# A change to a kernel

A Trainium2 kernel in raw Bass for eight cores. Each change is traced through the code before it is run; then its result is given, and at the end why.

## The inputs

From the reference program:

~~~python
D_MODEL = 1024
BATCH = 2
SEQ = 8192
DEPTH = 1
GRID_W = 64
CTX_LEN = 256
HEAD_DIM = 64
N_Q_HEADS = 8
N_KV_HEADS = 2
GQA_GROUP = N_Q_HEADS // N_KV_HEADS
WINDOW = 128
BLOCK = 128
ROPE_BASE = 10000.0
ROPE_PAIRS = HEAD_DIM // 4
N_GMLP_GROUPS = 8
GMLP_GROUP_DIM = 64
GMLP_WIDTH = N_GMLP_GROUPS * GMLP_GROUP_DIM
CHUNK = 128
FFN_HIDDEN = ((8 * D_MODEL // 3 + 255) // 256) * 256
Q_W = N_Q_HEADS * HEAD_DIM
KV_W = N_KV_HEADS * HEAD_DIM
IN_SPLITS = (Q_W, Q_W + KV_W, Q_W + 2 * KV_W, Q_W + 2 * KV_W + GMLP_WIDTH,
             Q_W + 2 * KV_W + 2 * GMLP_WIDTH, Q_W + 2 * KV_W + 2 * GMLP_WIDTH + D_MODEL)
IN_W = Q_W + 2 * KV_W + 2 * GMLP_WIDTH + 2 * D_MODEL
LN_EPS = 1e-5
NEG_INF = -1e30
DEEPNORM_ALPHA = (2 * DEPTH) ** 0.25
DEEPNORM_BETA = (8 * DEPTH) ** -0.25
kernel_name = 'hybrid_window_gqa_gmlp_dit_block'
def setup_inputs(seed: int = 0) -> dict:
    key = jax.random.key(seed)
    ks = jax.random.split(key, 21)
    f32 = jnp.float32
    def nrm(k, shape, s):
        return jax.random.normal(k, shape, f32) * s
    return {
        'x': nrm(ks[0], (BATCH, SEQ, D_MODEL), 1.0),
        'c': nrm(ks[1], (BATCH, D_MODEL), 1.0),
        'ctx': nrm(ks[2], (BATCH, CTX_LEN, D_MODEL), 1.0),
        'c_ctx': nrm(ks[3], (D_MODEL,), 1.0),
        'w_ada': nrm(ks[4], (DEPTH, D_MODEL, 6 * D_MODEL), 0.5 * D_MODEL ** -0.5),
        'b_ada': nrm(ks[5], (DEPTH, 6 * D_MODEL), 0.02),
        'w_in': nrm(ks[6], (DEPTH, D_MODEL, IN_W), D_MODEL ** -0.5),
        'attn_sink': nrm(ks[7], (DEPTH, N_Q_HEADS), 0.5),
        'gmlp_ln_g': 1.0 + nrm(ks[8], (DEPTH, GMLP_WIDTH), 0.02),
        'gmlp_ln_b': nrm(ks[9], (DEPTH, GMLP_WIDTH), 0.02),
        'w_spatial': nrm(ks[10], (DEPTH, N_GMLP_GROUPS, CHUNK, CHUNK), CHUNK ** -0.5),
        'b_spatial': 1.0 + nrm(ks[11], (DEPTH, N_GMLP_GROUPS, CHUNK), 0.02),
        'w_branch_a': nrm(ks[12], (DEPTH, Q_W, D_MODEL), Q_W ** -0.5),
        'w_branch_b': nrm(ks[13], (DEPTH, GMLP_WIDTH, D_MODEL), GMLP_WIDTH ** -0.5),
        'w_out': nrm(ks[14], (DEPTH, D_MODEL, D_MODEL), DEEPNORM_BETA * D_MODEL ** -0.5),
        'ln1_g': 1.0 + nrm(ks[15], (DEPTH, D_MODEL), 0.02),
        'ln1_b': nrm(ks[16], (DEPTH, D_MODEL), 0.02),
        'w_ffn_in': nrm(ks[17], (DEPTH, D_MODEL, 2 * FFN_HIDDEN), D_MODEL ** -0.5),
        'w_ffn_out': nrm(ks[18], (DEPTH, FFN_HIDDEN, D_MODEL), DEEPNORM_BETA * FFN_HIDDEN ** -0.5),
        'ln2_g': 1.0 + nrm(ks[19], (DEPTH, D_MODEL), 0.02),
        'ln2_b': nrm(ks[20], (DEPTH, D_MODEL), 0.02),
    }
~~~

## The kernel

This version passes the check below. Parts that the changes do not touch are left out, as marked.

~~~python
import numpy as np
from contextlib import ExitStack
import concourse.bass as bass
import concourse.mybir as mybir
from concourse.bass_utils import run_bass_kernel_spmd
F32 = mybir.dt.float32
BF16 = mybir.dt.bfloat16
AF = mybir.ActivationFunctionType
ALU = mybir.AluOpType
NCORES = 8
D = 1024
T = 2048
NT = 16
TH = 2304
NTH = 18
CTX = 256
FFH = 2816
NF = 22
FG = 2
NR = NF // FG
# ... lines 21 to 23 left out
SEQ = 8192
# ... lines 25 to 35 stand in the diff
        self.sem = es.enter_context(nc.semaphore(name))
# ... lines 37 to 39 left out
    def mark(self, step, by=1):
        self.value += by
        self.table[step] = self.value
        return self.sem, by
    def upto(self, step):
        return self.sem, (self.table[step] if self.final else 1)
# ... lines 46 to 51 left out
def running_order():
# ... lines 53 to 59 stand in the diff
    def due(lag, *what):
        queue.append((clock[0] + lag, len(plan), what))
    def flush(until=None):
        while queue:
            first = min(queue, key=lambda q: q[0])
            if until is not None and first[0] > until:
                return
            queue.remove(first)
            step(*first[2])
    def main(*what):
        step(*what)
        clock[0] += 0.87 * len(SETS[what[1]]) if what[0] == 'dn' else cost[what[0]]
        flush(clock[0])
# ... lines 73 to 81 stand in the diff
            main('turn', first, n, c, bank)
            step('mod', first, n, c, bank, 'dve' if split and c % 2 else 'act')
    def norms(*ns):
        for n in ns:
            step('norm', n, stat())
    step('constants')
    for n in range(4):
        step('x_in', n)
    step('wada0_in', 0), step('ident_in'), step('wada0_in', 1)
    step('wu_in', 0), step('wu_in', 1)
# ... lines 92 to 110 stand in the diff
    step('ada0', 2), step('warm', 2)
    step('part', 0, 0), step('part', 0, 1)
    step('turn', 0, 4, 2, 6), step('turn', 0, 4, 3, 7)
    step('ada0', 3), step('warm', 3)
    step('mod', 0, 4, 2, 6, 'act'), step('mod', 0, 4, 3, 7, 'dve')
    step('part', 0, 2), step('part', 0, 3)
    for m in range(4):
# ... lines 118 to 130 stand in the diff
    for m in range(5):
        step('part', 3, m)
    for m in range(4):
# ... lines 134 to 176 stand in the diff
        main('unit_u', m, 2, acc())
        if m:
            step('x_in', 15 + m)
    for t in range(8, 12):
# ... lines 181 to 196 stand in the diff
            turns(16, 2, range(4 * m - 8, 4 * m - 4))
# ... lines 198 to 223 stand in the diff
            main('ada', 3 + j, 5)
            if j < 3:
                step('ada_in', 5 + j)
# ... lines 227 to 233 stand in the diff
        i, g = FIRST_PASS[n]
        for x in range(2):
# ... lines 236 to 241 stand in the diff
        ada[0] += 1
        main('ada', k, 5)
        if k + 2 < 16:
            step('ada_in', k + 2)
    def fill_late(j, i):
        n = j - 4
        if i < 2:
            main('gate', *FIRST_PASS[n], i, units(), n % 3)
# ... lines 250 to 290 stand in the diff
        i, g = FIRST_PASS[n]
# ... lines 292 to 309 stand in the diff
        if t + 2 < NT:
            step('xres_in', t + 2)
        step('n1', t, stat())
        due(4.4 * slow, 'n1_scale', t, plan[-1][2])
        due(6.0 * slow, 'n1_affine', t)
        s = stat()
        due(13.0 * slow, 'n2', t, s)
# ... lines 317 to 322 stand in the diff
        for x in range(2):
            main('gate', i, g, x, c1(), (16 + u) % 3)
        for x in range(2):
# ... lines 326 to 344 stand in the diff
        main('gu', i, tg, fi, gu(), gu(), sg())
# ... lines 346 to 358 stand in the diff
                unit(i, tg, fi)
            if i:
                tile(8 + tg, late, 1.3)
    at = {(0, 0): 10, (0, 2): 11, (0, 4): 12, (0, 6): 13, (0, 7): 14, (1, 1): 15}
    flip = 0
    for n, rounds in enumerate(SETS):
        half = rounds[0] // NR
        nxt = SETS[n + 1] if n + 1 < len(SETS) else ()
        fill = [(i, tg, fi) for i in nxt for tg in (2 * (i // NR), 2 * (i // NR) + 1) for fi in range(FG)]
        per = -(-len(fill) // 8)
        last = rounds[-1] % NR == NR - 1
# ... lines 370 to 410 left out
def program(table):
    nc = bass.Bass("TRN2", target_bir_lowering=False)
    es = ExitStack()
    def din(name, shape):
        return nc.dram_tensor(name, list(shape), F32, kind="ExternalInput").ap()
# ... lines 416 to 426 left out
    wout_d = din("wout", [128, 8 * 1024])
    wst_d = din("wst", [128, 8 * 128])
    bsbc_d = din("bsbc", [128, 512])
    wff1_d = din("wff1", [NR, 128, FG, 8 * 256])
    wff2_d = din("wff2", [NR, 128, FG * 1024])
    ropec_d = din("ropec", [128, TH])
# ... lines 433 to 438 stand in the diff
    ln1b_d = din("ln1b", [128, D])
    ln2g_d = din("ln2g", [128, D])
    ln2b_d = din("ln2b", [128, D])
# ... lines 442 to 445 left out
    def at(kib, dtype, *shape):
        off = int(kib * KB)
        esz = 4 if dtype == F32 else 2
        n = int(np.prod(shape))
        assert off % 32 == 0 and off + n * esz <= ARENA_BYTES, (off, n * esz)
        a = arena[:, off // 2: off // 2 + n * esz // 2]
        if dtype == F32:
            a = a.bitcast(F32)
        if len(shape) == 2:
            a = a.rearrange('p (a b) -> p a b', a=shape[0])
        elif len(shape) == 3:
            a = a.rearrange('p (a b c) -> p a b c', a=shape[0], b=shape[1])
        elif len(shape) == 4:
            a = a.rearrange('p (a b c d) -> p a b c d', a=shape[0], b=shape[1], c=shape[2])
        return a
    def bk(i, n=1):
        return psum[:, i * 512:(i + n) * 512]
    def bkb(i):
        return psum[:, i * 512:(i + 1) * 512].bitcast(BF16)
# ... lines 465 to 467 left out
    def const(dtype, *shape):
        esz = 4 if dtype == F32 else 2
        off = cst[0]
# ... lines 471 to 476 stand in the diff
    modc = const(F32, 4, 4, 8)
    badac = const(F32, 4, 4, 8)
    cvec = const(F32, 16)
# ... lines 480 to 501 left out
    wst = at(139, BF16, 8, 128)
# ... lines 503 to 512 left out
    hcT = at(170, BF16, 8, CTX)
# ... lines 514 to 522 stand in the diff
    sbt = [at(166, F32, 512), at(172, F32, 512)]
    yatm = [at(168 + i, BF16, 512) for i in range(3)]
# ... lines 525 to 531 stand in the diff
    xnb2 = [at(166 + 2 * i, BF16, D) for i in range(2)]
    w1 = [at(x, BF16, FG, 8, 256) for x in (198, 142, 158)]
    w2 = [at(x, BF16, FG, 1024) for x in (54, 58, 70, 74, 46)]
# ... lines 535 to 541 left out
    def signal(name):
        return Signal(nc, es, name, table)
    acc_made = signal('acc_made')
    act_made = signal('act_made')
    ada_in = [signal('ada_in%d' % i) for i in range(3)]
# ... lines 547 to 554 left out
    c1_in = [signal('c1_in%d' % i) for i in range(5)]
    closed = signal('closed')
    cols_made = signal('cols_made')
# ... lines 558 to 583 left out
    masks_in = signal('masks_in')
# ... lines 585 to 589 left out
    nmr_made = signal('nmr_made')
# ... lines 591 to 596 stand in the diff
    res_sum = signal('res_sum')
# ... lines 598 to 604 stand in the diff
    scaled = signal('scaled')
    score_sum = signal('score_sum')
    silu_made = signal('silu_made')
    sin_made = signal('sin_made')
# ... lines 609 to 619 left out
    w1_in = [[signal('w1_in%d_%d' % (i, fi)) for fi in range(FG)] for i in range(3)]
# ... lines 621 to 627 stand in the diff
    wu_in = [signal('wu_in%d' % i) for i in range(4)]
    wv_in = signal('wv_in')
    wvb_in = signal('wvb_in')
# ... lines 631 to 638 stand in the diff
    def ada_tile(i):
# ... lines 640 to 662 left out
    rot_keys = [tuple(k[1:4]) for k in plan if k[0] == 'rot']
# ... lines 664 to 673 left out
    def tensor_engine(pe):
        free = {}
        known = set()
        def take(*banks):
            for step in dict.fromkeys(free.pop(bank) for bank in banks if bank in free):
                pe.wait_ge(*step)
        def landed(signal, what):
            if (signal.name, what) not in known:
                known.add((signal.name, what))
                pe.wait_ge(*signal.upto(what))
# ... lines 684 to 688 left out
        def product(out, pairs):
            n = len(pairs)
# ... lines 691 to 696 stand in the diff
# ... lines 697 to 701 left out
                else:
                    i, bank = k
                    key, w = ('later', i), ada_tile(i)
                    pe.wait_ge(*ada_in[ada_slot(i)].upto(i))
                take(bank)
                pm = bk(bank)[:, 0:4]
                for s in range(2):
                    last = product(pm[:, 2 * s:2 * s + 2],
# ... lines 710 to 728 left out
            elif kind == 'part':
# ... lines 730 to 738 left out
                for c in (2 * q, 2 * q + 1):
                    last = pe.matmul(bk(m), lhsT=wu[:, m, c, :] if m < 4 else wqk[:, 4, c, :], rhs=hT[:, c, 0:512],
                                     start=(c == 0), stop=(c == 7))
                if q == 3:
                    key = ('u', m, 0) if m < 4 else ('k', 4, 0)
                    last.then_inc(*unit_sum.mark(key))
                    free[m] = gelu_made.upto(key) if m < 4 else cos_made.upto(key)
            elif kind == 'qk':
                what, m, g, bank = k
                n = 256 if g == 4 else 512
                tokens(g)
                landed(wqk_in[m], 0)
                take(bank)
# ... lines 752 to 757 stand in the diff
                take(bank)
# ... lines 759 to 761 left out
            elif kind == 'unit_vb':
                t, bank, _ = k
# ... lines 764 to 813 left out
            elif kind == 'pv':
# ... lines 815 to 822 left out
                for h in range(4):
                    last = product(ob[:, h, 0:65], [(PT[j % 2][:, s, kv * 4 + h, :], value_tile(j, s)[0][:, kv, 0:65])
                                                    for s in range(5)])
                last.then_inc(*pv_sum.mark((j, kv)))
                free[4] = ya_made.upto((j, kv))
            elif kind == 'mix':
# ... lines 829 to 832 left out
                for c in range(4):
                    for gi in range(2):
                        last = pe.matmul(pf[gi * 64:(gi + 1) * 64, c * 128:(c + 1) * 128],
                                         lhsT=vn(j)[:, (2 * c + gi) * 64:(2 * c + gi + 1) * 64], rhs=wst[:, 2 * c + gi, :],
# ... lines 837 to 842 stand in the diff
                landed(c1_in[c1_slot(i)], i)
                take(bank)
                product(bk(bank), [(w[:, 8 + 8 * x + c, :], hT[:, c, g * 512:(g + 1) * 512]) for c in range(8)]
                        ).then_inc(*gate_sum.mark((i, g, x)))
                free[bank] = tanh_made.upto((i, g, x))
            elif kind == 'branch':
                i, g, x, bank, _ = k
# ... lines 850 to 856 stand in the diff
                product(bk(bank), [(w[:, 4 * x + c, :], (yaT, ybT)[x][:, g, c, :]) for c in range(4)]
# ... lines 858 to 867 left out
            elif kind == 'gu':
                i, tg, fi, b0, b1, _ = k
# ... lines 870 to 892 left out
    def scalar_engine(act):
        known = set()
        def landed(signal, what):
            if (signal.name, what) not in known:
                known.add((signal.name, what))
                act.wait_ge(*signal.upto(what))
        raws = gates = 0
        for kind, *k in plan:
# ... lines 901 to 903 left out
            elif kind == 'mod' and k[4] == 'act':
# ... lines 905 to 909 left out
                act.activation(out=dst, in_=bk(bank)[:, 0:128 * n], func=AF.Identity, scale=mcol(1, c, which),
                               bias=mcol(0, c, which)).then_inc(*mod_act.mark((first, c)))
# ... lines 912 to 916 left out
            elif kind == 'unit_vb':
                t, bank, _ = k
# ... lines 919 to 923 left out
            elif kind == 'raw' or kind == 'qk':
                what, m, g, bank = k
# ... lines 926 to 932 stand in the diff
            elif kind == 'unit_v':
                n, bank = k
                dst = vaug[:, n:n + 2, :, 0:64] if n < NTH else vcaug[:, :, :, 0:64]
# ... lines 936 to 969 left out
            elif kind == 'n2_scale':
# ... lines 971 to 974 left out
                elif t == 0:
                    act.wait_ge(*ya_in[0].upto(15))
# ... lines 977 to 979 left out
            elif kind == 'h2':
# ... lines 981 to 987 stand in the diff
                last.then_inc(*h2_made.mark(t))
            elif kind == 'gu':
                i, tg, fi, b0, _, r = k
# ... lines 991 to 1010 left out
    def vector_engine(dve):
        known = set()
        slot_free = {}
        def landed(signal, what):
            if (signal.name, what) not in known:
                known.add((signal.name, what))
                dve.wait_ge(*signal.upto(what))
# ... lines 1018 to 1032 left out
        raws = rots = 0
        for kind, *k in plan:
# ... lines 1035 to 1053 left out
            elif kind == 'ada':
# ... lines 1055 to 1062 left out
                if q == 3 and which == 0:
                    dve.wait_ge(*cols_made.upto(key))
                    dve.tensor_scalar(out=col, in0=col, scalar1=0.5, scalar2=None, op0=ALU.mult
                                      ).then_inc(*gate_made.mark(0))
            elif kind == 'mod' and k[4] == 'dve':
                first, n, c, bank, _ = k
                dve.wait_ge(*turned.upto((first, c)))
                dve.wait_ge(*cols_made.upto(('first', c // 2 * 2 + 1)))
# ... lines 1071 to 1073 left out
            elif kind == 'raw' or kind == 'qk':
# ... lines 1075 to 1095 stand in the diff
                dve.wait_ge(*gelu_made.upto(('vb', t)))
                statistics(s, ('vb', t), gvb[t % 3])
                slot_free[s] = vn_made.upto(t)
            elif kind == 'bias':
# ... lines 1100 to 1102 left out
                dve.wait_ge(*unit_sum.upto('bias'))
                for c in range(4):
                    last = dve.scalar_tensor_tensor(
# ... lines 1106 to 1108 left out
            elif kind == 'score' and k[1] in (0, 2):
                j, s, _ = k
# ... lines 1111 to 1116 left out
            elif kind == 'mix':
# ... lines 1118 to 1123 left out
                for c in range(4):
                    last = dve.scalar_tensor_tensor(
                        out=sb[:, c * 128:(c + 1) * 128], in0=bk(5)[:, c * 128:(c + 1) * 128], scalar=glgc[:, c:c + 1],
                        in1=bias2[:, c, :], op0=ALU.mult, op1=ALU.add)
                last.then_inc(*mix_made.mark(j))
                dve.wait_ge(*mix_made.upto(j))
                dve.tensor_tensor(out=ybT[:, g, :, tt], in0=sb.rearrange('p (a b) -> p a b', a=4), in1=guT[:, g, :, tt],
                                  op=ALU.mult).then_inc(*yb_made.mark(j))
            elif kind == 'pv':
                j, kv = k
                ya, dn = yatm[j % 3], dens[:, j % 2, kv]
# ... lines 1135 to 1137 left out
                dve.tensor_tensor(out=dn[:, 0:4], in0=ob[:, :, 64], in1=esk[:, 4 * kv:4 * kv + 4], op=ALU.add
                                  ).then_inc(*dens_made.mark((j, kv, 'sum')))
# ... lines 1140 to 1150 stand in the diff
                dve.wait_ge(*tanh_made.upto((i, g, x)))
# ... lines 1152 to 1154 left out
            elif kind == 'c2':
# ... lines 1156 to 1159 left out
                dve.scalar_tensor_tensor(out=xmid[t][:, hs], in0=xr2[t % 2][:, hs], scalar=ALPHA, in1=bk(bank), op0=ALU.mult,
                                         op1=ALU.add).then_inc(*res_made.mark((t, half)))
# ... lines 1162 to 1246 left out
    def gpsimd_engine(pool):
# ... lines 1248 to 1252 left out
        def shift(s, who):
            pool.tensor_scalar(out=mvr[:, s, 4:5], in0=mvr[:, s, 5:6], scalar1=mvr[:, s, 3:4], scalar2=1.0, op0=ALU.mult,
                               op1=ALU.mult).then_inc(*nmr_made.mark(who))
        rots = 0
        for kind, *k in plan:
            if kind == 'constants':
                pool.memset(neghalf, -0.5).then_inc(*filled.mark('half'))
            elif kind == 'wada0_in':
                i, = k
                pool.dma_start(out=flat(wada0[i]), in_=wada_d[FIRST[i]], max_dma_last_dim=4096
# ... lines 1263 to 1268 stand in the diff
            elif kind == 'wqk_in':
                m, = k
                pool.dma_start(out=flat(wqk[:, m]), in_=wqk_d[m], max_dma_last_dim=4096).then_inc(*wqk_in[m].mark(0, 16))
            elif kind == 'x_in' and 4 <= k[0] < 8:
                n, = k
                pool.dma_start(out=xr[n], in_=xh[n * 128:(n + 1) * 128, :], max_dma_last_dim=4096
                               ).then_inc(*x_in[n].mark(n, 16))
            elif kind == 'wv_in':
                pool.dma_start(out=flat(wv), in_=wv_d, max_dma_last_dim=4096).then_inc(*wv_in.mark(0, 16))
            elif kind == 'wvb_in':
                pool.dma_start(out=flat(wvb), in_=wvb_d, max_dma_last_dim=4096).then_inc(*wvb_in.mark(0, 16))
# ... lines 1280 to 1287 left out
            elif kind == 'ada_in':
# ... lines 1289 to 1291 left out
                elif i == 8:
                    pool.wait_ge(*roped.upto(('q', 3, 3)))
                elif i >= 2:
                    pool.wait_ge(*ada_sum.upto(('later', i - 2)))
                pool.dma_start(out=flat(ada_tile(i)), in_=wada_d[LATER[i]], max_dma_last_dim=4096
                               ).then_inc(*ada_in[ada_slot(i)].mark(i, 16))
            elif kind == 'norm':
# ... lines 1299 to 1303 left out
                    pool.wait_ge(*turned.upto((n // 4 * 4 - 4, 7)))
# ... lines 1305 to 1315 stand in the diff
                t, _, s = k
                power(s, ('vb', t))
                pool.tensor_scalar(out=vn(t), in0=gvb[t % 3], scalar1=mvr[:, s, 5:6], scalar2=mvr[:, s, 3:4], op0=ALU.add,
                                   op1=ALU.mult).then_inc(*vn_made.mark(t))
# ... lines 1320 to 1337 left out
            elif kind == 'branch' and k[2] == 1:
                i, g, _, _, r = k
# ... lines 1340 to 1344 left out
            elif kind == 'wout':
# ... lines 1346 to 1349 left out
                elif i == 3:
# ... lines 1351 to 1358 stand in the diff
                shift(s, ('n1', t))
            elif kind == 'n1_affine':
# ... lines 1361 to 1365 left out
                pool.tensor_tensor(out=xmid[t], in0=xmid[t], in1=ln1g, op=ALU.mult).then_inc(*affine_made.mark((t, 'half')))
                pool.wait_ge(*affine_made.upto((t, 'half')))
                pool.tensor_tensor(out=xmid[t], in0=xmid[t], in1=ln1b, op=ALU.add).then_inc(*affine_made.mark(t))
# ... lines 1369 to 1406 left out
            elif kind == 'store':
# ... lines 1408 to 1411 left out
                pool.tensor_tensor(out=xmid[t], in0=xmid[t], in1=ln2b, op=ALU.add).then_inc(*out_made.mark(t))
            elif kind == 'end':
# ... lines 1414 to 1417 left out
                pool.wait_ge(*closed.upto(NT - 2))
# ... lines 1419 to 1425 stand in the diff
                sp.dma_start(out=flat(badac.rearrange('p a b c -> p a (b c)')), in_=badac_d).then_inc(*badac_in.mark(0, 16))
            elif kind == 'x_in' and not 4 <= k[0] < 8:
                n, = k
                src = xh[n * 128:(n + 1) * 128, :] if n < NTH else ctxb[(n - NTH) * 128:(n - NTH + 1) * 128, :]
                if n == 8:
                    sp.wait_ge(*wqk_in[3].upto(0))
                if n >= 8:
                    sp.wait_ge(*normed.upto(n - 8 if n < 12 else n - 4))
                sp.dma_start(out=xr[x_slot(n)], in_=src).then_inc(*x_in[x_slot(n)].mark(n, 16))
            elif kind == 'rope_in':
                part, = k
                cols = (slice(0, 512), slice(512, 1024), slice(1024, TH))[part]
                sp.wait_ge(*(wada0_in[7].upto(7), wqk_in[3].upto(0), masks_in.upto(0))[part])
                sp.dma_start(out=ropec[:, cols], in_=ropec_d[:, cols]).then_inc(*ropec_in[part].mark(0, 16))
                sp.dma_start(out=ropes[:, cols], in_=ropes_d[:, cols]).then_inc(*ropes_in[part].mark(0, 16))
            elif kind == 'small_in':
                sp.dma_start(out=esink, in_=esink_d).then_inc(*esink_in.mark(0, 16))
# ... lines 1443 to 1460 stand in the diff
                sp.dma_start_transpose(out=yaT[:, g, :, tt], in_=yatm[j % 3]).then_inc(*ya_in[j % 3].mark(j, 16))
            elif kind == 'ada' and LATER[k[0]] in (11, 23):
                which = LATER[k[0]] // 12
                row = gate_d[which]
                sp.wait_ge(*(gate_made.upto(0) if which == 0 else cols_made.upto(('later', k[0]))))
# ... lines 1466 to 1470 left out
            elif kind == 'wout_in':
# ... lines 1472 to 1483 stand in the diff
                    sp.wait_ge(*branch_sum.upto((7, 0, 1)))
# ... lines 1485 to 1491 left out
            elif kind == 'n2_scale':
                t, _ = k
                sp.wait_ge(*xn2_made.upto(t))
                sp.dma_start_transpose(out=h2T[:, :, t * 128:(t + 1) * 128], in_=xnb2[t % 2]
                                       ).then_inc(*h2_in[t % 2].mark(t, 16))
# ... lines 1497 to 1503 stand in the diff
                    sp.wait_ge(*w2_made.upto((i, q - 2)))
# ... lines 1505 to 1543 left out
def _rope_tables(start):
# ... lines 1545 to 1553 left out
        Sg[d] = -np.sin(ang) if d < 32 else np.sin(ang)
# ... lines 1555 to 1560 stand in the diff
    w_ada = f(inp['w_ada'])[0]; b_ada = f(inp['b_ada'])[0]; w_in = f(inp['w_in'])[0]
    sink = f(inp['attn_sink'])[0]
# ... lines 1563 to 1595 left out
    wst = np.ascontiguousarray(w_s.transpose(2, 0, 1)).reshape(128, 8 * 128)
    bsbc = np.zeros((128, 4, 128), np.float32)
# ... lines 1598 to 1600 left out
    bsbc = bsbc.reshape(128, 512)
    glgc = np.ascontiguousarray(np.concatenate([glg.reshape(4, 128).T, glb.reshape(4, 128).T], 1))
    badac = np.zeros((128, 4, 4, 8), np.float32)
    for kind, off in enumerate((0, 1024, 3072, 4096)):
        col = b_ada[off:off + 1024].reshape(4, 2, 128).transpose(2, 0, 1)
# ... lines 1606 to 1610 left out
    wff1 = np.zeros((NR, 128, FG, 8, 256), np.float32)
    wff2 = np.zeros((NR, 128, FG, 1024), np.float32)
    for r in range(NR):
        for fi in range(FG):
# ... lines 1615 to 1618 left out
            wff2[r, :, fi, :] = w_ffn_out[fch * 128:(fch + 1) * 128, :]
# ... lines 1620 to 1625 stand in the diff
    maskN = (ki <= qi).astype(np.float32)
# ... lines 1627 to 1633 stand in the diff
        b = core // 4
# ... lines 1635 to 1663 left out
~~~

## The check

Each version is built for the chip and then run in the instruction-level simulator with its race detector on. The run must end, and the outputs must be finite and agree with the reference within bounds. A version can fail by a data race, a semaphore race, a deadlock, NaN or inf, wrong values, a read of memory that it has not written, or a refusal by the build. The simulator fills memory that was never written with NaN and refuses most reads of bytes that still belong to an earlier tile.

## Change 1, to the kernel above

~~~diff
--- before.py
+++ after.py
@@ -25,11 +25,11 @@
 KB = 1024
 ARENA_BYTES = 207 * KB
 FIRST = (0, 4, 1, 5, 2, 6, 3, 7)
-LATER = (12, 13, 14, 15, 16, 17, 18, 19, 8, 9, 10, 11, 20, 21, 22, 23)
+LATER = (8, 9, 10, 11, 12, 13, 14, 15, 16, 17, 18, 19, 20, 21, 22, 23)
 LAST_BUT_ONE = 0
 SETS = ((0, 1), (2, 3), (4, 5), (6, 7), (8, 9, 10), (11, 12), (13, 14), (15, 16), (17, 18, 19, 20, 21))
-FIRST_PASS = ((0, 0), (1, 0), (2, 0), (3, 0), (0, 1), (4, 0), (1, 1), (5, 0), (2, 1), (3, 1), (6, 0), (7, 0),
-              (5, 1), (4, 1), (6, 1), (7, 1))
+FIRST_PASS = ((3, 0), (4, 0), (0, 0), (1, 0), (3, 1), (4, 1), (2, 0), (0, 1), (1, 1), (2, 1), (5, 0), (5, 1),
+              (6, 0), (6, 1), (7, 0), (7, 1))
 class Signal:
     def __init__(self, nc, es, name, table):
         self.name = name
@@ -53,7 +53,7 @@
     plan = []
     queue = []
     clock = [0.0]
-    cost = dict(ada0=0.5, ada=0.5, warm=1.7, turn=0.23, part=0.43, qk=1.74, unit_u=1.74, unit_vb=1.74, unit_v=0.95,
+    cost = dict(ada0=0.5, ada=0.5, warm=1.7, turn=0.23, part=0.43, qk=1.74, rot=0.24, ya=0.24, unit_u=1.74, unit_vb=1.74, unit_v=0.95,
                 unit_kc=0.9, bias=0.4, score=0.27, pv=0.67, mix=0.35, gate=1.74, branch=0.87, c2=1.74, gu=3.48)
     def step(*what):
         plan.append(what)
@@ -73,9 +73,12 @@
     stat = Ring(*range(NST))
     acc = Ring(0, 1, 2, 3, 4)
     turn = Ring(5, 6, 7)
+    unturned = []
     def qk(kind, m, g, bank):
         main('qk', kind, m, g, bank)
-        due(3.4, 'rot', kind, m, g)
+        unturned.append((kind, m, g))
+    def rot(bank):
+        main('rot', *unturned.pop(0), bank)
     def turns(first, n, cs, split=False):
         for c in cs:
             bank = turn()
@@ -92,19 +95,19 @@
     step('wada0_in', 2), step('wada0_in', 3)
     step('wu_in', 2), step('wu_in', 3)
     step('wada0_in', 4), step('wada0_in', 5)
-    step('wqk_in', 4)
+    step('wqk_in', 4), step('perm_in')
     step('wada0_in', 6), step('wada0_in', 7)
+    norms(0)
     for n in range(4, 8):
         step('x_in', n)
-    for m in range(4):
-        step('wqk_in', m)
+    norms(1)
+    step('wqk_in', 0), step('wqk_in', 1)
+    norms(2)
+    step('wqk_in', 2), step('wqk_in', 3)
+    norms(3)
     step('wv_in'), step('wvb_in'), step('fills')
-    norms(0)
-    step('wst_in')
-    norms(1)
-    step('masks_in')
+    step('wst_in'), step('masks_in')
     step('ada_in', 0)
-    norms(2, 3)
     step('ada0', 0), step('ada0', 1)
     step('turn', 0, 4, 0, 6), step('turn', 0, 4, 1, 7)
     step('mod', 0, 4, 0, 6, 'act'), step('mod', 0, 4, 1, 7, 'dve')
@@ -118,13 +121,13 @@
         step('part', 1, m)
     step('turn', 0, 4, 4, 6), step('turn', 0, 4, 5, 7)
     step('ada0', 4), step('warm', 4)
-    step('ada0', 5), step('warm', 5)
+    step('ada0', 5)
     step('mod', 0, 4, 4, 6, 'act'), step('mod', 0, 4, 5, 7, 'dve')
     step('part', 0, 4), step('part', 1, 4)
     for m in range(5):
         step('part', 2, m)
     step('turn', 0, 4, 6, 6), step('turn', 0, 4, 7, 7)
-    step('ada0', 6), step('warm', 6)
+    step('ada0', 6)
     step('ada0', 7)
     step('rope_in', 0)
     step('mod', 0, 4, 6, 6, 'act'), step('mod', 0, 4, 7, 7, 'dve')
@@ -134,43 +137,53 @@
         step('gelu_u', m, 0, m)
     norms(4, 5)
     step('raw', 'k', 4, 0, 4)
-    due(3.4, 'rot', 'k', 4, 0)
+    unturned.append(('k', 4, 0))
     qk('q', 0, 0, acc())
-    norms(6, 7)
+    norms(6)
     qk('q', 1, 0, acc())
-    qk('q', 2, 0, acc())
+    norms(7)
+    rot(turn())
     step('rope_in', 1)
-    qk('q', 3, 0, acc())
-    main('unit_v', 0, acc())
     for n in range(8, 12):
         step('x_in', n)
+    qk('q', 2, 0, acc())
+    rot(turn())
+    qk('q', 3, 0, acc())
+    rot(turn())
+    main('unit_v', 0, acc())
+    rot(turn())
     main('unit_v', 2, acc())
+    rot(turn())
     turns(4, 4, range(8), True)
     main('unit_u', 0, 1, acc())
     main('unit_u', 1, 1, acc())
+    step('rope_in', 2), step('small_in')
     main('unit_u', 2, 1, acc())
-    step('rope_in', 2), step('small_in')
+    norms(8)
     main('unit_u', 3, 1, acc())
-    norms(8)
     qk('k', 4, 1, acc())
+    norms(9)
     qk('q', 0, 1, acc())
-    norms(9)
+    rot(turn())
     qk('q', 1, 1, acc())
-    step('x_in', 12)
+    rot(turn())
+    norms(10)
     qk('q', 2, 1, acc())
-    norms(10)
-    step('x_in', 13)
+    rot(turn())
     qk('q', 3, 1, acc())
+    rot(turn())
     norms(11)
     main('unit_vb', 0, acc(), stat())
-    step('x_in', 14)
+    rot(turn())
+    for n in range(12, 16):
+        step('x_in', n)
     main('unit_vb', 1, acc(), stat())
-    step('x_in', 15)
-    for t in range(2, 8):
+    main('unit_vb', 2, acc(), stat())
+    for t in range(3, 8):
         main('unit_vb', t, acc(), stat())
-        if t < 6:
-            turns(8, 4, (2 * t - 4, 2 * t - 3))
-        else:
+        if t < 7:
+            turns(8, 4, (2 * t - 6, 2 * t - 5))
+        if t > 5:
             main('unit_v', 2 * t - 8, acc())
     for m in range(4):
         norms(12 + m)
@@ -181,16 +194,22 @@
         main('unit_vb', t, acc(), stat())
         if t == 8:
             step('x_in', 19)
-        if t > 8:
-            turns(12, 4, (2 * t - 18, 2 * t - 17))
+        if t > 9:
+            turns(12, 4, (2 * t - 20, 2 * t - 19))
+    qk('q', 0, 2, acc())
+    turns(12, 4, (4, 5))
     norms(16)
-    qk('q', 0, 2, acc())
+    qk('q', 1, 2, acc())
+    rot(turn())
     turns(12, 4, (6, 7))
     norms(17)
-    qk('q', 1, 2, acc())
     main('ada', 0, acc()), step('ada_in', 2)
+    qk('q', 2, 2, acc())
+    rot(turn())
     for m in range(4):
         main('unit_u', m, 3, acc())
+        if m == 0:
+            rot(turn())
         if m < 2:
             norms(18 + m)
         else:
@@ -198,26 +217,32 @@
     step('ada_in', 1)
     main('unit_vb', 12, acc(), stat())
     step('c1_in', 0)
-    for t in range(13, 16):
-        main('unit_vb', t, acc(), stat())
-        turns(18, 2, ((0, 1, 2), (3, 4, 5), (6, 7))[t - 13])
     qk('k', 4, 4, acc())
+    main('unit_vb', 13, acc(), stat())
+    rot(turn())
+    turns(18, 2, (0, 1, 2))
+    main('unit_vb', 14, acc(), stat())
+    turns(18, 2, (3, 4, 5))
     main('ada', 1, acc()), step('ada_in', 3)
-    qk('q', 2, 2, acc())
+    main('unit_vb', 15, acc(), stat())
+    turns(18, 2, (6, 7))
+    main('bias', acc())
     step('c1_in', 1)
     main('unit_v', 16, acc())
+    main('ada', 2, acc()), step('ada_in', 4)
     main('unit_kc', acc())
     main('unit_v', 18, acc())
-    main('ada', 2, acc()), step('ada_in', 4)
-    main('bias', acc())
     step('sink')
     flush()
     units = Ring(6, 7)
     def fill_early(j, i):
         if i == 0:
+            if unturned:
+                rot(5)
             qk(*((('k', 4, 2), ('k', 4, 3), ('q', 1, 3), ('q', 3, 3))[j]), units())
         elif i == 1:
             main('unit_v', 8 + 2 * j, units())
+            rot(5)
         else:
             if j < 3:
                 qk('q', (3, 0, 2)[j], (2, 3, 3)[j], units())
@@ -227,7 +252,6 @@
             if j == 2:
                 step('c1_in', 2)
             if j == 3:
-                flush()
                 step('ada_in', 8)
                 step('c1_in', 3), step('c1_in', 4)
     def merge(n):
@@ -236,6 +260,8 @@
             main('branch', i, g, x, units(), n % 3)
         if i < 3 and g == 1:
             step('c1_in', 5 + i)
+        if n == 11:
+            step('c1_in', 8)
     ada = [7]
     def modulation():
         k = ada[0]
@@ -250,41 +276,50 @@
         else:
             if n >= 1:
                 merge(n - 1)
-            if n < 2 or n % 2 == 0:
+            if n < 9:
                 modulation()
+            if n >= 6:
+                wout_steps(1)
+    wout = [0]
+    def wout_steps(n):
+        for _ in range(n):
+            step('wout', wout[0])
+            if wout[0] < 7:
+                step('wout_in', wout[0] + 1)
+            wout[0] += 1
     pairs = Ring(0, 2)
     for j in range(NT):
         fill = fill_early if j < 4 else fill_late
+        if j == 9:
+            step('wout_in', 0)
         main('score', j, 0, pairs()), main('score', j, 2, pairs())
         fill(j, 0)
         if j:
             main('pv', j - 1, 0)
-        main('mix', j)
+        if j < 4:
+            fill(j, 1)
+        else:
+            main('mix', j)
         main('score', j, 1, pairs()), main('score', j, 3, pairs())
-        fill(j, 1)
+        if j >= 4:
+            fill(j, 1)
         if j:
             main('pv', j - 1, 1)
-            step('ya', j - 1)
+            if j - 1 != 3:
+                step('ya', j - 1)
+        if j < 4:
+            main('mix', j)
         main('score', j, 4, pairs())
+        if j == 4:
+            main('ya', 3)
         fill(j, 2)
-    wout = [0]
-    def wout_steps(n):
-        for _ in range(n):
-            step('wout', wout[0])
-            if wout[0] + 2 < 8:
-                step('wout_in', wout[0] + 2)
-            wout[0] += 1
-    step('wout_in', 0)
     main('gate', *FIRST_PASS[12], 0, units(), 0)
     main('pv', 15, 0)
     main('gate', *FIRST_PASS[12], 1, units(), 0)
     merge(11)
-    modulation()
     main('pv', 15, 1)
     step('ya', 15)
-    step('wout_in', 1)
     merge(12)
-    step('c1_in', 8)
     wout_steps(1)
     c1 = Ring(0, 1, 2, 6)
     for n in range(13, 16):
@@ -292,18 +327,15 @@
         for x in range(2):
             main('gate', i, g, x, c1(), n % 3)
         if n == 13:
-            modulation()
-            wout_steps(2)
+            wout_steps(1)
         for x in range(2):
             main('branch', i, g, x, c1(), n % 3)
-        if n == 14:
+        if n == 13:
             step('c1_in', 9)
         if n == 15:
             step('c1_in', 10)
             step('xres_in', 0), step('xres_in', 1)
             step('ln1_in')
-        if n >= 14:
-            wout_steps(2)
     def tile(t, ring, slow=1.0):
         for half in range(2):
             main('c2', t, half, ring())
@@ -317,6 +349,13 @@
         due(16.5 * slow, 'n2_scale', t, s)
         if t % 2:
             due(21.0 * slow, 'h2', t)
+    w2 = [0]
+    def w2_steps(n, pace, lag=6.5):
+        for k in range(n):
+            if w2[0] < 4 * 2 * NR:
+                due(k * pace, 'w2_in', w2[0] // 4, w2[0] % 4)
+                due(k * pace + lag, 'w2', w2[0] // 4, w2[0] % 4)
+                w2[0] += 1
     res = Ring(3, 4)
     for u in range(16):
         i, g = 8 + u // 2, 2 + u % 2
@@ -326,19 +365,19 @@
             main('branch', i, g, x, c1(), (16 + u) % 3)
         if u % 2 and u < 10:
             step('c1_in', 11 + u // 2)
-        if u == 0:
-            wout_steps(1)
         if u == 2:
             step('w1_in', 0)
         if u == 11:
             step('w1_in', 1)
+        if u == 15:
+            step('w1_in', 2)
+            w2_steps(8, 4.0)
         if u % 2:
             tile(u // 2, res)
-    step('w1_in', 2)
     late = Ring(4, 5)
     gu = Ring(0, 1, 6, 7)
     sg = Ring(0, 1)
-    w1, w2 = [3], [0]
+    w1 = [3]
     def unit(i, tg, fi):
         if ('h2', 4 * tg + 3) in [q[2] for q in queue]:
             flush(next(q[0] for q in queue if q[2] == ('h2', 4 * tg + 3)))
@@ -346,13 +385,6 @@
         if (tg % 2, fi) == (1, 1) and w1[0] < 2 * NR:
             due(0.5, 'w1_in', w1[0])
             w1[0] += 1
-    def w2_steps(n, pace, lag=6.5):
-        for k in range(n):
-            if w2[0] < 4 * 2 * NR:
-                due(k * pace, 'w2_in', w2[0] // 4, w2[0] % 4)
-                due(k * pace + lag, 'w2', w2[0] // 4, w2[0] % 4)
-                w2[0] += 1
-    w2_steps(8, 3.8)
     for tg in range(2):
         for i in (0, 1):
             for fi in range(FG):
@@ -433,6 +465,7 @@
     ropes_d = din("ropes", [128, TH])
     masks_d = din("masks", [128, 4 * 128])
     ident_d = din("ident", [128, 128])
+    perm_d = din("perm", [128, 128])
     esink_d = din("esink", [128, 8])
     glgc_d = din("glgc", [128, 8])
     ln1g_d = din("ln1g", [128, D])
@@ -471,6 +504,7 @@
         cst[0] += (int(np.prod(shape)) * esz + 31) // 32 * 32
         return at(off / KB, dtype, *shape)
     ident = const(BF16, 128)
+    perm = const(BF16, 128)
     masks = const(BF16, 4, 128)
     esink = const(F32, 8)
     esk = const(F32, 8)
@@ -514,9 +548,7 @@
     ropec = at(174, F32, TH)
     ropes = at(183, F32, TH)
     qraw = [at(192 + i, BF16, 512) for i in range(2)]
-    qrot = [at(194 + i, BF16, 512) for i in range(2)]
-    qcos = [at(196 + 2 * i, F32, 512) for i in range(3)]
-    qsin = [at(202 + 2 * i, F32, 512) for i in range(2)]
+    rt = [at(194 + 4 * i, F32, 2, 512) for i in range(2)]
     g1bc = at(202, F32, 1024)
     wada1b = [at(194, BF16, 8, 256), at(88, BF16, 8, 256)]
     PT = [at(78, BF16, 5, 8, 128), at(110, BF16, 5, 8, 128)]
@@ -525,7 +557,7 @@
     wc1 = [at(x, BF16, 24, 128) for x in (154, 160, 142, 182, 188)]
     th = [at(150, F32, 2, 512), at(174, F32, 2, 512), at(178, F32, 2, 512)]
     woutb = at(182, BF16, 8, 1024)
-    wstage = [at(x, F32, 1024) for x in (198, 170)]
+    wstage = at(198, F32, 1024)
     xr2 = [at(46, F32, D), at(62, F32, D)]
     ln1g = at(50, F32, D)
     ln1b = at(66, F32, D)
@@ -591,6 +623,7 @@
     normed = signal('normed')
     out_done = [signal('out_done%d' % i) for i in range(4)]
     out_made = signal('out_made')
+    perm_in = signal('perm_in')
     pv_sum = signal('pv_sum')
     raw_made = signal('raw_made')
     res_made = signal('res_made')
@@ -598,7 +631,7 @@
     ropec_in = [signal('ropec_in%d' % i) for i in range(3)]
     roped = signal('roped')
     ropes_in = [signal('ropes_in%d' % i) for i in range(3)]
-    rot_in = [signal('rot_in%d' % i) for i in range(2)]
+    rot_sum = signal('rot_sum')
     rs_made = signal('rs_made')
     rstd_made = signal('rstd_made')
     sc_made = signal('sc_made')
@@ -621,7 +654,7 @@
     w2_made = signal('w2_made')
     w2_stage_in = [signal('w2_stage_in%d' % i) for i in range(2)]
     wada0_in = [signal('wada0_in%d' % i) for i in range(8)]
-    wout_in = [signal('wout_in%d' % i) for i in range(2)]
+    wout_in = signal('wout_in')
     wout_made = signal('wout_made')
     wqk_in = [signal('wqk_in%d' % i) for i in range(5)]
     wst_in = signal('wst_in')
@@ -631,8 +664,10 @@
     x_in = [signal('x_in%d' % i) for i in range(8)]
     xn2_made = signal('xn2_made')
     xres_in = [signal('xres_in%d' % i) for i in range(2)]
+    ya3_made = signal('ya3_made')
     ya_in = [signal('ya_in%d' % i) for i in range(3)]
     ya_made = signal('ya_made')
+    ya_sum = signal('ya_sum')
     yb_made = signal('yb_made')
     def ada_slot(i):
         return i % 2 if i < 8 else 2 - i % 2
@@ -691,6 +726,7 @@
             for i, (w, x) in enumerate(pairs):
                 last = pe.matmul(out, lhsT=w, rhs=x, start=(i == 0), stop=(i == n - 1))
             return last
+        rots = 0
         for kind, *k in plan:
             if kind == 'ada0' or kind == 'ada':
                 if kind == 'ada0':
@@ -752,6 +788,16 @@
                 product(bk(bank)[:, 0:n], [(wqk[:, m, c, :], hT[:, c, g * 512:g * 512 + n]) for c in range(8)]
                         ).then_inc(*unit_sum.mark((what, m, g)))
                 free[bank] = cos_made.upto((what, m, g))
+            elif kind == 'rot':
+                what, m, g, bank = k
+                n = 256 if g == 4 else 512
+                landed(perm_in, 0)
+                pe.wait_ge(*raw_made.upto((what, m, g)))
+                take(bank)
+                pe.matmul(bk(bank)[:, 0:n], lhsT=perm, rhs=qraw[rots % 2][:, 0:n], start=True, stop=True
+                          ).then_inc(*rot_sum.mark((what, m, g)))
+                free[bank] = sin_made.upto((what, m, g))
+                rots += 1
             elif kind == 'unit_u':
                 m, g, bank = k
                 tokens(g)
@@ -837,6 +883,13 @@
                                          start=True, stop=True)
                 last.then_inc(*mix_sum.mark(j))
                 free[5] = mix_made.upto(j)
+            elif kind == 'ya' and k[0] == 3:
+                pe.wait_ge(*ya_made.upto((3, 1)))
+                take(5)
+                for c in range(4):
+                    last = pe.transpose(bkb(5)[:, c * 128:(c + 1) * 128], yatm[0][:, c * 128:(c + 1) * 128], ident)
+                last.then_inc(*ya_sum.mark(3))
+                free[5] = ya3_made.upto(3)
             elif kind == 'gate':
                 i, g, x, bank, _ = k
                 w = wc1[c1_slot(i)]
@@ -850,7 +903,10 @@
                 w = wc1[c1_slot(i)]
                 if x == 0:
                     for j in range(4 * g, 4 * g + 4):
-                        landed(ya_in[j % 3], j)
+                        if j == 3:
+                            landed(ya3_made, 3)
+                        else:
+                            landed(ya_in[j % 3], j)
                 else:
                     landed(yb_made, 4 * g + 3)
                 take(bank)
@@ -926,7 +982,7 @@
                 n = 256 if g == 4 else 512
                 act.wait_ge(*unit_sum.upto((what, m, g)))
                 if raws >= 2:
-                    act.wait_ge(*rot_in[raws % 2].upto((*rot_keys[raws - 2], 3)))
+                    act.wait_ge(*rot_sum.upto(rot_keys[raws - 2]))
                 act.activation(out=qraw[raws % 2][:, 0:n], in_=bk(bank)[:, 0:n], func=AF.Copy
                                ).then_inc(*raw_made.mark((what, m, g)))
                 raws += 1
@@ -981,7 +1037,7 @@
                 t, = k
                 act.wait_ge(*h2_in[0].upto(t - 1))
                 act.wait_ge(*h2_in[1].upto(t))
-                landed(cols_made, ('later', 7))
+                landed(cols_made, ('later', 11))
                 for c in range(8):
                     hp = h2T[:, c, (t - 1) * 128:(t + 1) * 128]
                     last = act.activation(out=hp, in_=hp, func=AF.Identity, scale=mcol(3, c, 0), bias=mcol(2, c, 0))
@@ -1075,21 +1131,19 @@
                 what, m, g, bank = k
                 n, col = (256 if g == 4 else 512), g * 512
                 landed(ropec_in[min(col // 512, 2)], 0)
-                if raws >= 3:
-                    dve.wait_ge(*roped.upto(rot_keys[raws - 3]))
+                if raws >= 2:
+                    dve.wait_ge(*roped.upto(rot_keys[raws - 2]))
                 dve.wait_ge(*raw_made.upto((what, m, g)))
-                dve.tensor_tensor(out=qcos[raws % 3][:, 0:n], in0=bk(bank)[:, 0:n], in1=ropec[:, col:col + n], op=ALU.mult
+                dve.tensor_tensor(out=rt[raws % 2][:, 0, 0:n], in0=bk(bank)[:, 0:n], in1=ropec[:, col:col + n], op=ALU.mult
                                   ).then_inc(*cos_made.mark((what, m, g)))
                 raws += 1
             elif kind == 'rot':
-                what, m, g = k
+                what, m, g, bank = k
                 n, col = (256 if g == 4 else 512), g * 512
                 landed(ropes_in[min(col // 512, 2)], 0)
-                if rots >= 2:
-                    dve.wait_ge(*roped.upto(rot_keys[rots - 2]))
-                dve.wait_ge(*rot_in[rots % 2].upto((what, m, g, 3)))
-                dve.tensor_tensor(out=qsin[rots % 2][:, 0:n], in0=qrot[rots % 2][:, 0:n], in1=ropes[:, col:col + n],
-                                  op=ALU.mult).then_inc(*sin_made.mark((what, m, g)))
+                dve.wait_ge(*rot_sum.upto((what, m, g)))
+                dve.tensor_tensor(out=rt[rots % 2][:, 1, 0:n], in0=bk(bank)[:, 0:n], in1=ropes[:, col:col + n], op=ALU.mult
+                                  ).then_inc(*sin_made.mark((what, m, g)))
                 rots += 1
             elif kind == 'unit_vb':
                 t, _, s = k
@@ -1140,11 +1194,18 @@
                 dve.wait_ge(*dens_made.upto((j, kv, 'sum')))
                 dve.reciprocal(out=dn[:, 4:8], in_=dn[:, 0:4]).then_inc(*dens_made.mark((j, kv, 'inverse')))
                 if kv == 0 and j >= 3:
-                    dve.wait_ge(*ya_in[j % 3].upto(j - 3))
+                    if j - 3 == 3:
+                        dve.wait_ge(*ya_sum.upto(3))
+                    else:
+                        dve.wait_ge(*ya_in[j % 3].upto(j - 3))
                 dve.wait_ge(*dens_made.upto((j, kv, 'inverse')))
                 dve.tensor_tensor(out=ya[:, kv * 256:(kv + 1) * 256].rearrange('p (g d) -> p g d', g=4), in0=ob[:, :, 0:64],
                                   in1=dn[:, 4:8].unsqueeze(2).to_broadcast([128, 4, 64]), op=ALU.mult
                                   ).then_inc(*ya_made.mark((j, kv)))
+            elif kind == 'ya' and k[0] == 3:
+                dve.wait_ge(*ya_sum.upto(3))
+                dve.tensor_copy(out=yaT[:, 0, :, 384:512], in_=bkb(5)[:, 0:512].rearrange('p (a b) -> p a b', a=4)
+                                ).then_inc(*ya3_made.mark(3))
             elif kind == 'branch':
                 i, g, x, bank, r = k
                 t2 = th[r][:, x]
@@ -1263,6 +1324,8 @@
                                ).then_inc(*wada0_in[i].mark(i, 16))
             elif kind == 'ident_in':
                 pool.dma_start(out=ident, in_=ident_d, max_dma_last_dim=4096).then_inc(*ident_in.mark(0, 16))
+            elif kind == 'perm_in':
+                pool.dma_start(out=perm, in_=perm_d, max_dma_last_dim=4096).then_inc(*perm_in.mark(0, 16))
             elif kind == 'wu_in':
                 m, = k
                 pool.dma_start(out=flat(wu[:, m]), in_=wu_d[m], max_dma_last_dim=4096).then_inc(*wu_in[m].mark(0, 16))
@@ -1305,11 +1368,11 @@
                 pool.tensor_scalar(out=xnb[n % 4], in0=xr[x_slot(n)], scalar1=mvr[:, s, 5:6], scalar2=mvr[:, s, 3:4],
                                    op0=ALU.add, op1=ALU.mult).then_inc(*normed.mark(n))
             elif kind == 'rot':
-                what, m, g = k
+                what, m, g, _ = k
                 n = 256 if g == 4 else 512
                 dst = kT[:, g * 512:g * 512 + n] if what == 'k' else qT[:, g, m, :]
                 pool.wait_ge(*sin_made.upto((what, m, g)))
-                pool.tensor_tensor(out=dst, in0=qcos[rots % 3][:, 0:n], in1=qsin[rots % 2][:, 0:n], op=ALU.add
+                pool.tensor_tensor(out=dst, in0=rt[rots % 2][:, 0, 0:n], in1=rt[rots % 2][:, 1, 0:n], op=ALU.add
                                    ).then_inc(*roped.mark((what, m, g)))
                 rots += 1
             elif kind == 'unit_vb':
@@ -1351,8 +1414,8 @@
                     pool.wait_ge(*branch_sum.upto((4, 1, 1)))
                 elif i == 6:
                     pool.wait_ge(*ada_sum.upto(('later', 14)))
-                pool.wait_ge(*wout_in[i % 2].upto(i))
-                pool.tensor_tensor(out=woutb[:, i, :], in0=wstage[i % 2], in1=g1bc, op=ALU.mult).then_inc(*wout_made.mark(i))
+                pool.wait_ge(*wout_in.upto(i))
+                pool.tensor_tensor(out=woutb[:, i, :], in0=wstage, in1=g1bc, op=ALU.mult).then_inc(*wout_made.mark(i))
             elif kind == 'n1':
                 t, s = k
                 power(s, ('n1', t))
@@ -1419,7 +1482,6 @@
                 x = xmid[NT - 2][:, 512:1024]
                 pool.tensor_tensor(out=x, in0=x, in1=ln2b[:, 512:1024], op=ALU.add).then_inc(*out_made.mark(NT - 2))
     def sync_engine(sp):
-        raws = 0
         for kind, *k in plan:
             if kind == 'constants':
                 sp.dma_start(out=cvec, in_=cvec_d).then_inc(*cvec_in.mark(0, 16))
@@ -1443,18 +1505,7 @@
                 sp.dma_start(out=glgc, in_=glgc_d).then_inc(*glgc_in.mark(0, 16))
                 sp.dma_start(out=flat(badag), in_=badag_d).then_inc(*badag_in.mark(0, 16))
                 sp.dma_start(out=flat(bias2), in_=bsbc_d).then_inc(*bias_in.mark(0, 16))
-            elif kind == 'raw' or kind == 'qk':
-                what, m, g, _ = k
-                n, r = (256 if g == 4 else 512), raws % 2
-                if raws >= 2:
-                    sp.wait_ge(*sin_made.upto(rot_keys[raws - 2]))
-                sp.wait_ge(*raw_made.upto((what, m, g)))
-                for a in range(4):
-                    b = a ^ 1
-                    sp.dma_start(out=qrot[r][a * 32:(a + 1) * 32, 0:n], in_=qraw[r][b * 32:(b + 1) * 32, 0:n]
-                                 ).then_inc(*rot_in[r].mark((what, m, g, a), 16))
-                raws += 1
-            elif kind == 'ya':
+            elif kind == 'ya' and k[0] != 3:
                 j, = k
                 g, tt = j // 4, slice((j % 4) * 128, (j % 4 + 1) * 128)
                 sp.wait_ge(*ya_made.upto((j, 1)))
@@ -1472,12 +1523,9 @@
                 i, = k
                 if i == 0:
                     sp.wait_ge(*roped.upto(('q', 3, 3)))
-                elif i == 1:
-                    sp.wait_ge(*ya_in[2].upto(14))
-                    sp.wait_ge(*yb_made.upto(15))
                 else:
-                    sp.wait_ge(*wout_made.upto(i - 2))
-                sp.dma_start(out=wstage[i % 2], in_=wout_d[:, i * 1024:(i + 1) * 1024]).then_inc(*wout_in[i % 2].mark(i, 16))
+                    sp.wait_ge(*wout_made.upto(i - 1))
+                sp.dma_start(out=wstage, in_=wout_d[:, i * 1024:(i + 1) * 1024]).then_inc(*wout_in.mark(i, 16))
             elif kind == 'xres_in':
                 t, = k
                 if t == 0:
@@ -1497,7 +1545,7 @@
             elif kind == 'w2_in':
                 i, q = k
                 if i == 0 and q == 0:
-                    sp.wait_ge(*wout_made.upto(7))
+                    sp.wait_ge(*ya_in[2].upto(14))
                 elif i == 0 and q == 1:
                     sp.wait_ge(*merged_made.upto((14, 3)))
                 elif q >= 2:
@@ -1555,6 +1603,11 @@
     C = C.astype(np.float32)
     Sg = Sg.astype(np.float32)
     return np.concatenate([C, C], 0), np.concatenate([Sg, Sg], 0)
+def _perm_matrix():
+    P = np.zeros((128, 128), np.float32)
+    for m in range(128):
+        P[m ^ 32, m] = 1.0
+    return P
 def prep_inputs(inp):
     f = lambda a: np.ascontiguousarray(np.asarray(a, dtype=np.float32))
     x = f(inp['x']); c = f(inp['c']); ctx = f(inp['ctx']); c_ctx = f(inp['c_ctx'])
@@ -1620,6 +1673,7 @@
     wff1 = wff1.reshape(NR, 128, FG, 2048)
     wff2 = wff2.reshape(NR, 128, FG * 1024)
     ident = np.eye(128, dtype=np.float32)
+    perm = _perm_matrix()
     ki = np.arange(128)[:, None]
     qi = np.arange(128)[None, :]
     maskP = (ki >= qi).astype(np.float32)
@@ -1627,7 +1681,7 @@
     zero = np.zeros((128, 128), np.float32)
     bc = lambda v: np.ascontiguousarray(np.broadcast_to(v[None, :], (128, v.shape[0])))
     shared = dict(wada=wada_t, badac=badac, badag=badag, wqk=wqk, wu=wu, wv=wv, wvb=wvb, wc1=wc1, wout=wout_t,
-                  wst=wst, bsbc=bsbc, wff1=wff1, wff2=wff2, ident=ident, esink=bc(sink),
+                  wst=wst, bsbc=bsbc, wff1=wff1, wff2=wff2, ident=ident, perm=perm, esink=bc(sink),
                   glgc=glgc, ln1g=bc(ln1g), ln1b=bc(ln1b), ln2g=bc(ln2g), ln2b=bc(ln2b))
     in_maps = []
     for core in range(NCORES):
~~~

### Trace

1. Hunks in order.
 - `LATER` and `FIRST_PASS` are reordered: modulation and merge order, `ada_in` contents, `wc1` slots.
 - `cost` gains `rot=0.24, ya=0.24`.
 - `qk` no longer queues `due(3.4, 'rot', ...)`. It appends to `unturned`, and `rot(bank)` pops the head and issues it with a PSUM bank.
 - The prologue adds `perm_in` and moves `norms(0)` to `norms(3)`, `x_in` and the weight loads; two `warm` steps go.
 - The body places `rot(turn())` by hand (banks 5, 6, 7), and moves `x_in`, `turns`, `ada` and `bias`.
 - `fill_early` uses `rot(5)` and drops `flush()`; `wout` moves into the late fills; `ya` of 3 becomes a TensorE transpose in bank 5; `w2_steps` moves.
 - Memory: `perm` is added; `qrot`, `qcos` (three slots) and `qsin` (two) become `rt`, two slots of [2, 512] F32; `wstage` becomes one buffer.
 - Signals: `perm_in`, `rot_sum`, `ya3_made`, `ya_sum` and a single `wout_in`.
 - Engines: TensorE gains `rot` and `ya`; ScalarE waits on `rot_sum`; VectorE's `qk` wait goes from three back to two back; VectorE and GpSimd use `rt`; SyncE loses the swap DMAs; `h2` waits for later 11.
 - The host adds `_perm_matrix`.

2. Permutation. `P[m ^ 32, m] = 1.0` with `lhsT=perm` gives out[m] = q[m ^ 32]. The removed DMAs copied block `a ^ 1` of 32 rows into block `a`, which is the same map. Both operands are BF16 and the output is fp32, 512 columns, one bank. VectorE reads the bank as its only PSUM input (`in1=ropes` is SBUF). `pool.dma_start(out=perm, in_=perm_d` casts F32 to BF16, which the Trainium skill allows from GpSimd's queue, and `landed(perm_in, 0)` orders the read. Legal.

3. `rt` space: a slot is 2*512*4 = 4096 bytes, so the slots lie at 194–198 and 198–202 KiB. `qraw` ends at 194 and `g1bc` starts at 202. No overlap with either.

4. Plan order of the first rotations. The printed run is contiguous: `step('raw', 'k', 4, 0, 4)`, `unturned.append(('k', 4, 0))`, `qk('q', 0, 0, acc())`, `norms(6)`, `qk('q', 1, 0, acc())`, `norms(7)`, `rot(turn())`. `step` appends to the plan at once and `main` calls `step` first. No `rot` is queued through `due` any more, so `flush` cannot insert one. The order is raw k40, qk q00, qk q10, rot k40, then after the `x_in` steps qk q20, rot q00, qk q30, rot q10.

5. ScalarE on this order: the third raw (q10, `raws` = 2) does `act.wait_ge(*rot_sum.upto(rot_keys[raws - 2]))`, that is `rot_sum` of k40. TensorE issues q10's product, then rot k40, which needs `raw_made` of k40 and the bank. It does not need raw q10. Can ScalarE then go on? By these two waits, yes: TensorE need not wait for ScalarE's q10 copy before doing rot k40.

6. VectorE on the same order. The code is
 `if raws >= 2: dve.wait_ge(*roped.upto(rot_keys[raws - 2]))`, placed before the cosine product.
 - raw k40: `raws` = 0, no wait, writes `rt[0][:, 0]`.
 - qk q00: `raws` = 1, no wait, writes `rt[1][:, 0]`.
 - qk q10: `raws` = 2, waits for `roped` of `rot_keys[0]`.
 `rot_keys` takes `k[1:4]` of each `rot` step, so `rot_keys[0]` = ('k', 4, 0); the added bank is at index 4 and is excluded.

7. Who raises `roped` for k40? GpSimd's `rot` branch, after `pool.wait_ge(*sin_made.upto((what, m, g)))`. Who raises `sin_made` for k40? VectorE's own `rot` branch, at plan step rot k40. That step stands after qk q10 in the plan, and VectorE walks the plan in order on a FIFO queue. So VectorE blocks at q10's cosine on `roped` = 1, GpSimd blocks on `sin_made` = 1, and the instruction that would raise it is behind VectorE's blocked wait.

8. Could `roped` already have reached 1 from another mark? The only printed mark is in GpSimd's `rot`, and k40 is the first such step. Its table value is 1 and the semaphore stands at 0. Could the wait be one from the sizing pass? `upto` returns 1 there and the table value is also 1 in the final pass, so the number is the same. Could the tail of `running_order` (left out) reorder the plan? Nothing printed suggests it, and the old code shows the same distance: `due(3.4)` against two costs of 1.74 put rot k40 after q10. There `raws >= 3` with three `qcos` slots made q10 wait for nothing, and q20 waited for `roped` of k40, whose `rot` stood before it. The slot count went from three to two while the plan still issues two more `qk` steps before the head's `rot`.

9. The pattern recurs. qk q20 (`raws` = 3) would wait for `roped` of q00, whose VectorE `rot` comes after q20. In the second group, k41, q01, rot k41, q11, rot q01: q11 waits for k41, which has been issued, so q01 waits for q30 and q11 for k41. That group runs one deep and closes, which leaves the first group as the fatal one.

10. Remaining places, briefly.
 - `wout`: six steps at n = 6..11, one after `merge(12)`, one at n = 13, eight in all. `wout_in` i waits for `wout_made` i-1, one slot, consistent. The wait for `woutb` block 0 is left out.
 - `ya` of 3: `yatm[0]` is rewritten at j = 6 after `ya_sum`; bank 5 is handed back by `ya3_made`. Closed.
 - `ada_in` 8 waits for `roped` of ('q', 3, 3), a GpSimd self-wait. At j = 3 the `rot(5)` before `qk` of q33 and the one after `unit_v` drain the list, so q33's rotation precedes it.

11. Is anything certain to be met earlier? `perm` costs 256 bytes; the constant region's end is left out. The prologue moves keep GpSimd's normalisations behind their `x_in` loads on other queues, and no printed wait there points backwards. The first certain stop is VectorE at qk q10: VectorE waits for GpSimd, GpSimd waits for VectorE, on every schedule. TensorE and ScalarE then stall through `cos_made` and the PSUM banks. The forecast is a deadlock.

Verdict before the run: it deadlocks (chance of passing: 4 in 100).

### Result

The version deadlocked.

~~~text
DeadlockException: Deadlock detected!
simulate(): machine quiescent with 5 timeline(s) still parked — deadlock:
  Core 0: PL waits for DVE, DVE waits for PL.
  Core 0: PL is stuck at I-9386 (EventSemaphore, just before kernel.py:1311): stat_ready (Sem187) is 7 and must be >= 8. DVE I-7418 (TensorScalarPtr, kernel.py:1085) would add 1, but comes 10 instructions after I-7408, where DVE is stuck; 60 more instructions would add to it.
  Core 0: DVE is stuck at I-7408 (EventSemaphore, just before kernel.py:1137): roped (Sem173) is 0 and must be >= 1. PL I-9392 (TensorTensor, kernel.py:1375) would add 1, but comes 6 instructions after I-9386, where PL is stuck; 20 more instructions would add to it.
  Core 0: PE is stuck at I-376 (EventSemaphore, just before kernel.py:797): sin_made (Sem184) is 0 and must be >= 1. DVE I-7421 (TensorTensor, kernel.py:1145) would add 1, but comes 13 instructions after I-7408, where DVE is stuck; 20 more instructions would add to it.
  Core 0: SP is stuck at I-10253 (EventSemaphore, just before kernel.py:1496): normed (Sem159) is 7 and must be >= 9. PL I-9390 (TensorScalarPtr, kernel.py:1368) would add 1, but comes 4 instructions after I-9386, where PL is stuck; 12 more instructions would add to it.
  Core 0: ACT is stuck at I-6301 (EventSemaphore, just before kernel.py:993): unit_sum (Sem193) is 10 and must be >= 11. PE I-394 (Matmult, kernel.py:727) would add 1, but comes 18 instructions after I-376, where PE is stuck; 54 more instructions would add to it.
~~~

## Trying a fix

Steps 6, 7 and 9 found it: DVE waits before line 1137 with `roped` 0 of 1, while `sin_made`, also 0 of 1, is raised at I-7421 behind it. PL's `stat_ready` 7 of 8 is the same blockage. The repair can put each `rot` before the second-next `qk`, keeping two `rt` slots, since `g1bc` starts at 202.

~~~diff
--- before.py
+++ after.py
@@ -141,4 +141,5 @@
     qk('q', 0, 0, acc())
     norms(6)
+    rot(turn())
     qk('q', 1, 0, acc())
     norms(7)
@@ -154,5 +155,4 @@
     rot(turn())
     main('unit_v', 2, acc())
-    rot(turn())
     turns(4, 4, range(8), True)
     main('unit_u', 0, 1, acc())
~~~

The first group becomes k40, q00, rot k40, q10, rot q00, q20, rot q10, q30, rot q20, rot q30. Each cosine then waits only for a rotation already passed by VectorE, and GpSimd meets rot k40 before norm 7. Five pops remain for five entries, so banks and later groups stay in step. The main risk is a fault hidden behind this one, in the early modulation, `wout` or `w2` moves, whose waits are partly left out; that risk is moderate. Chance of passing: 72 in 100.

The patched version passed the check.

The run confirms the cure: it ended without deadlock or race, in the simulator, not on a chip. The check found no fault behind this one in the `wout`, `w2` or modulation moves. Given up is one later product between each of the group's five products and its rotation. The later groups already kept this order.

## Why change 1 failed

The deciding rule comes from the code: two `rt` slots allow at most one later `qk` before the head's rotation. Before the change, three `qcos` slots and `raws >= 3` let q10 pass without waiting for a rotation. A chip would hang too (not run): the waits sit in each engine's own stream, and the Trainium skill's page "Debugging Trainium Hangs" names unsatisfiable semaphore waits as a cause.

The trace in hindsight. The forecast was right. Steps 4, 6 and 7 decided it.
Step 7, "GpSimd blocks on `sin_made` = 1": it is parked earlier, on `stat_ready`, likely at norm 7, which also precedes the rotation of k40.
Step 11, "stall through `cos_made`": TensorE is held by `sin_made`, likely at the fourth rotation, which takes k40's bank, and ScalarE by `unit_sum`.
Step 9's second stop (q20 on q00) is also gone in the patched version. Step 10 left the wait for `woutb` block 0 open; it rests on left-out lines, the failing run never reached it, and the patched version passed with it.

To carry over. When a change cuts a rotating buffer to k slots or moves its producers or consumers, list them in plan order: the in-order engine that waits at step n for step n-k must already have passed its own part of step n-k, and no other engine on that path may need, before it finishes step n-k, anything that the waiting engine issues after that wait.
